# A change to a kernel

A Trainium2 kernel in raw Bass. Each change is traced through the code before it is run; then its result is given, and at the end why.

## The inputs

From the reference program:

~~~python
D_MODEL = 1024
BATCH = 1
SEQ = 1024
DEPTH = 1
HEAD_DIM = 64
ATTN_GROUPS = ((128, 1), (512, 4), (2048, 16))
HEADS_PER_GROUP = 4
N_ATTN_HEADS = HEADS_PER_GROUP * len(ATTN_GROUPS)
ATTN_WIDTH = N_ATTN_HEADS * HEAD_DIM
ATTN_OUT_WIDTH = HEADS_PER_GROUP * HEAD_DIM
LRU_WIDTH = D_MODEL
LRU_BLOCKS = 16
LRU_BLOCK_WIDTH = LRU_WIDTH // LRU_BLOCKS
LRU_C = 8.0
CONV_WIDTH = 4
N_EXPERTS = 16
CAPACITY_FACTOR = 2
EXPERT_FF = 2 * D_MODEL
ROPE_THETA = 10000.0
NORM_EPS = 1e-6
NEG_INF = -1e30
IN_WIDTH = 3 * ATTN_WIDTH + 2 * LRU_WIDTH + 2 * D_MODEL
IN_SPLITS = (ATTN_WIDTH, 2 * ATTN_WIDTH, 3 * ATTN_WIDTH, 3 * ATTN_WIDTH + LRU_WIDTH,
             3 * ATTN_WIDTH + 2 * LRU_WIDTH, 3 * ATTN_WIDTH + 2 * LRU_WIDTH + D_MODEL)
kernel_name = 'hybrid_dilated_attn_rglru_ec_moe_block'
~~~

The reference program's inputs, by name, type and shape:

~~~text
x: float32 [1, 1024, 1024]
c: float32 [1, 1024]
positions: int32 [1, 1024]
w_ada: float32 [1, 1024, 6144]
b_ada: float32 [1, 6144]
norm1_w: float32 [1, 1024]
w_in: float32 [1, 1024, 6400]
q_norm_w: float32 [1, 12, 64]
k_norm_w: float32 [1, 12, 64]
conv_w: float32 [1, 4, 1, 1024]
conv_b: float32 [1, 1024]
lru_w_a: float32 [1, 2, 16, 64, 64]
lru_b_a: float32 [1, 2, 1024]
lru_w_x: float32 [1, 2, 16, 64, 64]
lru_b_x: float32 [1, 2, 1024]
lru_lambda: float32 [1, 2, 1024]
w_attn_branch: float32 [1, 256, 1024]
w_lru_branch: float32 [1, 1024, 1024]
w_out: float32 [1, 1024, 1024]
norm2_w: float32 [1, 1024]
w_router: float32 [1, 1024, 16]
w_gate: float32 [1, 16, 1024, 2048]
w_up: float32 [1, 16, 1024, 2048]
w_down: float32 [1, 16, 2048, 1024]
~~~

## The kernel

This version passes the check below. Parts that the changes do not touch are left out, as marked.

~~~python
from contextlib import ExitStack
import numpy as np
import concourse.bass as bass
from concourse import mybir
P = 128
F32 = mybir.dt.float32
F32R = mybir.dt.float32r
I32 = mybir.dt.int32
U32 = mybir.dt.uint32
ALU = mybir.AluOpType
ACT = mybir.ActivationFunctionType
AX = mybir.AxisListType
D = 1024
T = 1024
KC = D // P
TT = T // P
HALF = 512
HD = 64
GROUPS = 3
ROWS = 32
# ... lines 21 to 29 left out
RAW = 3
# ... lines 31 to 41 left out
C_EPS = C_ONE + 1
# ... lines 43 to 54 left out
C_GROUP = C_ROW0 + TT
C_SLOT = C_GROUP + E
# ... lines 57 to 108 left out
class Build:
# ... lines 110 to 114 left out
        self.items = {}
        counts = {"ada": 0, "split": 0, "pe": 0}
        self.freed_by = []
        for kind, n, reader in self.plan:
# ... lines 119 to 134 left out
        self.split_ready = self.sem("split_ready")
        self.pair_done = self.sem("pair_done")
# ... lines 137 to 141 left out
        self.hi = self.sb("hi_ring", [P, 2, D], F32R, ctx)
        self.lo = self.sb("lo_ring", [P, 2, D], F32R, ctx)
# ... lines 144 to 147 left out
    def sem(self, name):
        return self.ctx.enter_context(self.nc.semaphore(name))
# ... lines 150 to 162 left out
        if kind in ("v", "ga", "gl"):
# ... lines 164 to 172 left out
        if kind in ("lru", "vv"):
# ... lines 174 to 177 left out
    def fetch_count(self, sp, total):
        while self.issued < total:
            u = self.issued
            k, m, _ = self.plan[u]
            if u >= RAW:
                group, count = self.freed_by[u - RAW]
# ... lines 184 to 208 left out
        if kind in ("lru", "vv"):
# ... lines 210 to 213 left out
    def shaped(self, ring, kind, slot):
        if kind == "v":
            return ring[:, slot, :].rearrange("p (c n) -> p c n", c=4)
        if kind in ("lru", "vv"):
            return ring[:, slot, :].rearrange("p (c n) -> p c n", c=2)
        if kind == "out":
            return ring[:, slot, :]
        return ring[:, slot, :].rearrange("p (c n) -> p c n", c=KC)
    def split_high(self, act, kind, n, i):
        k = self.items[(kind, n)] + i
        if (kind, n) == ("vv", 2):
            n = 0
        self.arrived(act, kind, n)
        if k >= 2:
            act.wait_ge(self.pair_done, k - 1)
        self.nc.scalar.activation(self.shaped(self.hi, kind, k % 2), self.item(kind, n, i),
                                  ACT.Copy).then_inc(self.hi_ready, 1)
    def split_low(self, dve, kind, n, i):
        k = self.items[(kind, n)] + i
        if (kind, n) == ("vv", 2):
            n = 0
        dve.wait_ge(self.hi_ready, k + 1)
        self.nc.vector.tensor_tensor(self.shaped(self.lo, kind, k % 2), self.item(kind, n, i),
                                     self.shaped(self.hi, kind, k % 2).bitcast(F32),
                                     ALU.subtract).then_inc(self.split_ready, 1)
    def project(self, out2, kind, n, i, moving_hi, moving_lo, halves=(0, 1)):
        k = self.items[(kind, n)] + i
        self.nc.tensor.wait_ge(self.split_ready, k + 1)
        whi, wlo = (self.shaped(r, kind, k % 2) for r in (self.hi, self.lo))
        for half in halves:
            cols = slice(half * HALF, (half + 1) * HALF)
            for c in range(KC):
                for w, a in ((whi, moving_hi), (whi, moving_lo), (wlo, moving_hi)):
                    last = self.nc.tensor.matmul(out2[:, cols], w[:, c, :], a[:, c, cols],
                                                 start=(c == 0 and w is whi and a is moving_hi),
                                                 stop=(c == KC - 1 and w is wlo))
        if 1 in halves:
            last.then_inc(self.pair_done, 1)
        return last
FIRST_COLS, LATER_COLS = slice(0, P), slice(P, T)
class Chain:
    def __init__(self, eng, sem, n=0):
        self.eng, self.sem, self.n = eng, sem, n
# ... lines 257 to 260 left out
def out_high(b, act, g, n):
    b.arrived(act, "out", n)
    b.nc.scalar.activation(g.h_hi[:, 2 * n:2 * n + 2, :], b.unit("out", n), ACT.Copy).then_inc(b.out_hi, 1)
def out_low(b, dve, g, n, parts=(0, 1)):
    dve.wait_ge(b.out_hi, n + 1)
    if len(parts) == 2:
        b.nc.vector.tensor_tensor(g.h_lo[:, 2 * n:2 * n + 2, :], b.unit("out", n),
                                  g.h_hi[:, 2 * n:2 * n + 2, :].bitcast(F32), ALU.subtract).then_inc(b.out_read, 1)
# ... lines 269 to 292 left out
        at = 2 * ada_columns(u) + i
        last = b.nc.tensor.matmul(ps_mod[:, at:at + 1], acc[:, u % 2, i * P:(i + 1) * P],
                                  ones_col, start=True, stop=True)
    last.then_inc(acc_free, 1)
def stage_front(b, g):
# ... lines 298 to 303 left out
    with ExitStack() as ctx:
# ... lines 305 to 309 left out
        v_ps, v_read, link, mod_ready = b.sem("v_ps"), b.sem("v_read"), b.sem("dve_link"), b.sem("mod_ready")
# ... lines 311 to 317 left out
        h_hi, h_lo, pool_link = b.sem("h_hi"), b.sem("h_lo"), b.sem("pool_link")
# ... lines 319 to 372 left out
        def _(act):
# ... lines 374 to 388 left out
            for t in range(TT):
# ... lines 390 to 394 left out
                nc.scalar.activation(std[:, t:t + 1], ss[:, t:t + 1], ACT.Sqrt, scale=1.0 / D,
                                     bias=const[:, C_EPS:C_EPS + 1]).then_inc(x_std, 1)
            for i in range(2):
                b.split_high(act, "qk", 0, i)
            for t in range(TT // 2, TT):
# ... lines 400 to 402 left out
                for dst, c in ((xt_six[:, 4:6, tile], 0), (xt_two[:, :, tile], 2)):
                    nc.scalar.activation(dst, bank[:, c:c + 2, :], ACT.Copy).then_inc(xt_read_act, 1)
            act.wait_ge(xt_read, dve_reads(TT - 1))
            act.wait_ge(xt_read_act, act_reads(TT - 1))
            for c in range(KC):
                if c == KC - 2:
                    act.wait_ge(folded, 256)
                    act.wait_ge(h_lo, 2)
                    nc.scalar.activation(sin[:, :], angle[:, :], ACT.Sin, scale=const[:, C_SIGN:C_SIGN + 1]).then_inc(trig, 1)
                    nc.scalar.activation(cos[:, :], angle[:, :], ACT.Abs).then_inc(trig, 1)
                    act.wait_ge(trig, 2)
                    nc.scalar.activation(cos[:, :], cos[:, :], ACT.Sin, scale=-1.0,
                                         bias=const[:, C_PI2:C_PI2 + 1]).then_inc(trig, 1)
                act.wait_ge(mod1_ready, c // 2 + 1)
                nc.scalar.activation(g.h_hi[:, c, :], x_t(c), ACT.Identity, scale=mod[:, 8 + c:9 + c],
                                     bias=mod[:, c:c + 1]).then_inc(h_hi, 1)
            b.split_high(act, "qk", 1, 0)
            for j in range(n_qk):
                act.wait_ge(b.pair_done, item(j) + 1)
# ... lines 422 to 427 left out
                nc.scalar.activation(raw_qk[:, j % 2, :], proj_out(j), ACT.Identity,
                                     scale=par_a[:, w:w + 1]).then_inc(sq_ready, 1)
                if j == 0:
                    for at in (0, ROWS):
                        nc.scalar.activation(head_rows[at:at + ROWS, :, :],
                                             const[at:at + ROWS, C_ID + at:C_ID + at + n_heads].unsqueeze(2).to_broadcast(
                                                 [ROWS, n_heads, HD]), ACT.Copy).then_inc(rstd_hi, 1)
                    nc.scalar.activation(head_rows[2 * ROWS:P, :, :],
                                         const[2 * ROWS:P, C_ID:C_ID + n_heads].unsqueeze(2).to_broadcast(
                                             [P - 2 * ROWS, n_heads, HD]), ACT.Copy).then_inc(rstd_hi, 1)
                    nc.scalar.activation(r_split[2 * ROWS:P, :],
                                         const[2 * ROWS:P, C_ID:C_ID + 1].to_broadcast([P - 2 * ROWS, T]),
                                         ACT.Copy).then_inc(rstd_hi, 1)
# ... lines 441 to 450 left out
            def v0_out(t):
                act.wait_ge(v_ps, t + 1)
                nc.scalar.activation(g.v0[:, t, :], ps_a[:, t % 4, 0:UNIT], ACT.Copy).then_inc(v_read, 1)
# ... lines 454 to 458 left out
            for h in range(2):
                nc.scalar.activation(rstd[:, halves[h]], ps_s[ROWS * h:ROWS * (h + 1), h, :], ACT.Sqrt,
                                     bias=const[0:ROWS, C_EPS:C_EPS + 1]).then_inc(std_ready, 1)
            for t in range(3, V0_TILES):
# ... lines 463 to 465 left out
                if t == lag - 4:
                    act.wait_ge(inverted, 1)
                    nc.scalar.activation(r_split[0:ROWS, :], rstd[:, :], ACT.Copy).then_inc(rstd_hi, 1)
            b.split_high(act, "vv", 0, 1)
            for i in range(2):
                b.split_high(act, "vv", 1, i)
            for t in range(4):
                act.wait_ge(v_ps, V0_TILES + t + 1)
# ... lines 474 to 479 stand in the diff
        @block.gpsimd
        def _(pool):
# ... lines 482 to 503 left out
        def _(dve):
# ... lines 505 to 538 left out
            def modulate(c):
                dve.wait_ge(h_hi, c + 1)
                chain(nc.vector.tensor_scalar(x_t(c), x_t(c), mod[:, 8 + c:9 + c], mod[:, c:c + 1], ALU.mult, ALU.add))
                nc.vector.tensor_tensor(g.h_lo[:, c, :], x_t(c), g.h_hi[:, c, :].bitcast(F32), ALU.subtract).then_inc(h_lo, 1)
# ... lines 543 to 589 left out
            for m in range(V0_TILES - lag):
                normalise(m)
                b.split_low(dve, "vv", 0, m)
            for k, (r, m, t) in enumerate(vv_steps):
                if V0_TILES - lag + k < n_spread:
                    normalise(V0_TILES - lag + k)
                if (r, m, t) in ((0, 0, 3), (0, 1, 3)):
                    b.split_low(dve, "vv", 1, m)
                if (r, m, t) in ((1, 2, 3), (1, 3, 3)):
# ... lines 599 to 604 stand in the diff
            nc.vector.scalar_tensor_tensor(out=mod[:, 32:40], in0=mod[:, 32:40], scalar=1.0,
                                           in1=par_a[:, A_N2:A_N2 + 8], op0=ALU.add,
                                           op1=ALU.mult).then_inc(mod_ready, 1)
        @block.tensor
        def _(pe):
# ... lines 610 to 656 left out
            def first_two(c):
                pe.wait_ge(h_lo, c + 1)
                for i in range(2):
                    k = item(i)
                    pe.wait_ge(b.split_ready, k + 1)
                    whi, wlo = (b.shaped(r, "qk", k % 2) for r in (b.hi, b.lo))
# ... lines 663 to 666 left out
                    if c == KC - 1:
                        last.then_inc(b.pair_done, 1)
# ... lines 669 to 707 left out
            for part in range(2):
                pe.wait_ge(b.split_ready, k + part + 1)
# ... lines 710 to 713 left out
            for t in range(V0_TILES):
# ... lines 715 to 718 left out
                if t == V0_TILES - 2:
# ... lines 720 to 722 left out
                    first_part.then_inc(b.pair_done, 1)
# ... lines 724 to 726 left out
                if t == V0_TILES - 1:
                    v0_part(t, 1)
                    pe.wait_ge(v_ps, V0_TILES)
                    pe.sem_inc(b.pair_done, 1)
# ... lines 731 to 735 left out
            for k, (r, m, t) in enumerate(vv_steps):
                if t == 0:
                    pe.wait_ge(b.split_ready, vv_item(m) + 1)
                first, final = m == (0, 2)[r], m == vv_last[r]
# ... lines 740 to 751 left out
                if final:
                    last.then_inc(v_ps, 1)
                    if t == 3 and r == 1:
                        pe.wait_ge(v_ps, V0_TILES + 4 * r + 4)
                        pe.sem_inc(b.pair_done, 1)
                elif t == 3 and (r, m) not in ((0, 2), (0, 3)):
                    last.then_inc(b.pair_done, 1)
# ... lines 759 to 761 left out
                    ada_sum(b, pe, {1: 21, 3: 22, 5: 23}[m], acc, g.acc_free, ps_mod, const[:, C_ONE:C_ONE + 1])
def stage_attention(b, g):
# ... lines 764 to 770 stand in the diff
        t_ps, t_read_act, t_read_dve = b.sem("t_ps"), b.sem("t_read_act"), b.sem("t_read_dve")
# ... lines 772 to 777 stand in the diff
        prob_t = [own_t[:, 0, :], own_t[:, 1, :], spare_t[:, 0, :], spare_t[:, 1, :]]
        own0 = b.sb("own0", [P, 2, 2, 2, TT], ctx=ctx)
# ... lines 780 to 783 left out
        ps_s, ps_e = g.ps_proj[:, 0:3, :], g.ps_proj[:, 3, :]
        ps_x, ps_y = (g.ps_proj[:, n:n + 2, :].rearrange("p a n -> p (a n)") for n in (0, 2))
# ... lines 786 to 791 stand in the diff
        row12, row0 = const[:, C_ROW12:C_ROW0], const[:, C_ROW0:C_GROUP]
        spread_bank = lambda h, n: (ps_t, ps_o)[n // 2][:, n % 2, :] if h else ps_e
        block = ctx.enter_context(nc.Block())
        def window(m):
            first, end = max(0, P * m - HD), min(T, P * m + P + HD)
            at = first - (P * m - HD)
# ... lines 798 to 802 left out
        def _(pe):
            def scores(k):
                h, m = steps[k]
                tile, keys1 = slice(m * P, (m + 1) * P), slice(m // 2 * WINDOW, (m // 2 + 1) * WINDOW)
                at, end, first, last_key = window(m)
# ... lines 808 to 813 left out
                score(0, 2, ps_s[:, 2, 0:P], tile).then_inc(s_ps, 1)
# ... lines 815 to 817 left out
                score(0, 1, ps_s[:, 0, WINDOW:HALF], keys1).then_inc(s_ps, 1)
                pe.wait_ge(s_ps, 3 * k + 1)
                score(1, 2, ps_s[:, 2, P:2 * P], tile).then_inc(s_ps, 1)
            def transpose(u):
# ... lines 822 to 826 left out
                for n, (at, _, _) in enumerate(blocks0(m)):
                    nc.tensor.transpose(ps_t[:, 0, n * P:(n + 1) * P], prob[:, u % SCORED, at:at + P], ident)
                for n in range(2, 5):
                    last = nc.tensor.transpose(flat_t[:, n * P:(n + 1) * P], prob[:, u % SCORED, n * P:(n + 1) * P], ident)
                last.then_inc(t_ps, 1)
            def values(k):
                h, m = steps[k]
                heads = [slice((2 * h + s) * HD, (2 * h + s + 1) * HD) for s in range(2)]
                pe.wait_ge(t_read_act, 2 * k + 2)
                pe.wait_ge(t_read_dve, 2 * k + 2)
                if k >= 2:
                    pe.wait_ge(o_read, k - 1)
                tiles = [(g.v0[:, m + n, :], rows) for n, (_, *rows) in enumerate(blocks0(m))]
                tiles += [(v, (0, P)) for v in (g.v12[:, 2 * (m // 2), :], g.v12[:, 2 * (m // 2) + 1, :], g.v12[:, m, UNIT:])]
# ... lines 841 to 854 stand in the diff
                nc.tensor.matmul(ps_e[:, WINDOW:WINDOW + P], to12, wide[:, 0, 0:P], start=True, stop=True).then_inc(made, 1)
            def join_spread(h, n):
                pe.wait_ge(fed, 3 * h + 3)
                if h:
# ... lines 859 to 864 stand in the diff
                for i in range(4):
                    for s in range(2):
                        at = s * TT + 4 * (n % 2) + i
                        last = nc.tensor.matmul(spread_bank(h, n)[HD * s:HD * (s + 1), i * P:(i + 1) * P],
                                                by[:, at:at + 1].to_broadcast([P, HD]), ident, start=True, stop=True)
                last.then_inc(made, 1)
            parts = [lambda: join_out(0), lambda: None, lambda: join_back(0)] + [lambda n=n: join_spread(0, n) for n in range(4)]
# ... lines 872 to 877 stand in the diff
                        values(k - 2)
                    transpose(2 * k - 1)
                if 0 <= k - JOIN_AT - 1 < len(parts):
# ... lines 881 to 894 stand in the diff
                h, m = steps[u // 2]
                at, end, _, _ = window(m)
                p = prob[:, u % SCORED, :]
                act.wait_ge(max0, u + 1)
                nc.scalar.activation(p[:, at:end], p[:, at:end], ACT.Exp, scale=-1.0, bias=own0[:, h, 0, u % 2, m:m + 1],
                                     accum_out=own0[:, h, 1, u % 2, m:m + 1])
                act.wait_ge(max12, u + 1)
                nc.scalar.activation(p[:, WINDOW:KEYS], p[:, WINDOW:KEYS], ACT.Exp, scale=-1.0,
                                     bias=own12[:, h, 0, u % 2, m:m + 1],
                                     accum_out=own12[:, h, 1, u % 2, m:m + 1]).then_inc(p_ready, 1)
            def evacuate(u):
                act.wait_ge(t_ps, u + 1)
# ... lines 907 to 912 stand in the diff
            for u in range(n_units):
                softmax(u)
# ... lines 915 to 926 stand in the diff
            def maximum(u):
                h, m = steps[u // 2]
                at, end, _, _ = window(m)
                p, s = prob[:, u % SCORED, :], u % 2
                dve.wait_ge(s_ps, 3 * (u // 2) + 3)
                if u >= SCORED:
                    dve.wait_ge(t_ps, u - SCORED + 1)
# ... lines 934 to 944 left out
                dve.sem_inc(s_read, 1)
# ... lines 946 to 949 left out
                nc.vector.tensor_copy(prob_t[u % 4][:, HALF:KEYS], flat_t[:, HALF:KEYS]).then_inc(t_read_dve, 1)
            def keep(k):
# ... lines 952 to 958 stand in the diff
            two = lambda ap: ap.rearrange("p (q r) -> p q r", q=2)
            def join_out(h):
# ... lines 961 to 964 left out
                dve.sem_inc(fed, 1)
            def join_gap(h):
# ... lines 967 to 977 left out
                dve.sem_inc(gap_ready, 1)
            def join_back(h):
# ... lines 980 to 992 left out
                dve.sem_inc(fed, 1)
            def join_scale(h):
# ... lines 995 to 1002 left out
                dve.sem_inc(fed, 1)
            def join_mix(h, n):
                dve.wait_ge(made, 6 * h + 3 + n)
                dve.wait_ge(o_read, TT * (h + 1))
# ... lines 1007 to 1010 left out
                part = out12(h)[:, cols]
                nc.vector.tensor_tensor(part, part, spread_bank(h, n), ALU.mult).then_inc(mixed, 1)
# ... lines 1013 to 1016 left out
            for k in range(len(steps) + 1):
# ... lines 1018 to 1022 left out
                    maximum(2 * k + 1)
                if k:
                    evacuate(2 * k - 1)
# ... lines 1026 to 1032 stand in the diff
                    parts[k - JOIN_AT - 1]()
            keep(len(steps) - 1)
            join_out(1)
# ... lines 1036 to 1043 stand in the diff
    dve.wait_ge(b.pair_done, b.items[("xy", j)] + 1)
    y = g.area[:, (8 + j % 2) * T:(9 + j % 2) * T]
    w = lambda tap: g.par_b[:, B_CW + KC * tap + j:B_CW + KC * tap + j + 1]
    link(b.nc.vector.tensor_scalar(y, x, w(2), g.par_b[:, B_CB + j:B_CB + j + 1], ALU.mult, ALU.add))
    for tap, dst, src in ((0, y[:, 2:T], x[:, 0:T - 2]), (1, y[:, 1:T], x[:, 0:T - 1]), (3, y[:, 0:T - 1], x[:, 1:T])):
        ins = b.nc.vector.scalar_tensor_tensor(out=dst, in0=src, scalar=w(tap), in1=dst, op0=ALU.mult, op1=ALU.add)
        if tap < 3:
            link(ins)
    ins.then_inc(g.conv_done, 1)
def stage_lru(b, g):
# ... lines 1054 to 1060 stand in the diff
        link_act = b.sem("lru_link_act")
        wg = lambda j: g.acc[:, j % 2, :].rearrange("p (w n) -> p w n", n=P)
        recur, inp, decay, root, xc = (g.area[:, 2 * n * T:2 * (n + 1) * T].rearrange("p (a n) -> p a n", a=2)
                                       for n in range(5))
        crossed = b.sb("crossed", [P, 2, T], ctx=ctx)
        block_rows = [slice(0, HD), slice(HD, P)]
        DECAY, INPUT = 0, 1
        small = b.sb("small", [P, 4, 16], ctx=ctx)
        c4, c2n, half_bias = b.sb("c4", [P, 16], ctx=ctx), b.sb("c2n", [P, 16], ctx=ctx), b.sb("hb", [P, 32], ctx=ctx)
        ps_x, ps_y = g.ps_proj[:, 0:2, :], g.ps_proj[:, 2:4, :]
        ps_ga, ps_gx = b.ps("ps_gate_a", [P, 2, HALF], ctx), b.ps("ps_gate_x", [P, 2, HALF], ctx)
        flat = lambda t: t[:, :, :].rearrange("p a n -> p (a n)")
# ... lines 1073 to 1075 left out
        F, B = 0, 1
# ... lines 1077 to 1098 left out
                    gate_weights(j + 1)
        @block.scalar
        def _(act):
# ... lines 1102 to 1108 stand in the diff
                nc.scalar.activation(recur[:, way, :], flat(ps_ga), ACT.Tanh, scale=0.5,
                                     bias=half_bias[:, k:k + 1]).then_inc(sem[tanh], 1)
                if j:
                    act.wait_ge(sem[last_read], j)
                nc.scalar.activation(inp[:, way, :], flat(ps_gx), ACT.Tanh, scale=0.5,
                                     bias=half_bias[:, 16 + k:17 + k]).then_inc(sem[tanh], 1)
# ... lines 1115 to 1127 stand in the diff
                    b.split_high(act, "xy", j + 2, i)
                elif j + 2 == KC:
                    b.split_high(act, "ga", 0, i)
                elif i == 0:
                    b.split_high(act, "gl", 0, 0)
            for j in range(KC):
# ... lines 1134 to 1137 left out
                if j + 1 == KC:
                    act.wait_ge(sem["lru_done"], KC - 1)
                    act.wait_ge(b.pair_done, b.items[("ga", 0)] + 1)
                    nc.scalar.activation(g.gate(0), flat(ps_x), ACT.Tanh, scale=0.5).then_inc(g.gate_tanh, 1)
                for way in (F, B):
                    nc.scalar.activation(root[:, way, :], root[:, way, :], ACT.Sqrt).then_inc(sem["sqrt"], 1)
# ... lines 1144 to 1146 left out
            act.wait_ge(b.pair_done, b.items[("ga", 0)] + 2)
            nc.scalar.activation(g.third_gate, flat(ps_y), ACT.Tanh, scale=0.5).then_inc(g.gate_tanh, 1)
        @block.vector
        def _(dve):
            link = g.dve_chain = Chain(dve, g.dve_chain.sem, g.dve_chain.n)
            def conv_of(j):
                if j >= 2:
                    dve.wait_ge(sem["lru_done"], j - 1)
                conv(b, g, dve, link, j, flat(ps_x))
            def before_root(j, way, tanh):
# ... lines 1157 to 1171 stand in the diff
            link(nc.vector.reciprocal(s, s))
            link(nc.vector.tensor_tensor(s, e, s, ALU.mult))
            link(nc.vector.tensor_tensor(s2, s, s, ALU.mult))
            link(nc.vector.tensor_scalar(q, s2, 1.0 / 17, None, ALU.mult))
            for n in (15, 13, 11, 9, 7, 5, 3):
                link(nc.vector.scalar_tensor_tensor(out=q, in0=q, scalar=1.0 / n, in1=s2, op0=ALU.add, op1=ALU.mult))
            link(nc.vector.scalar_tensor_tensor(out=q, in0=q, scalar=1.0, in1=s, op0=ALU.add, op1=ALU.mult))
            link(nc.vector.tensor_scalar(q, q, 2.0, None, ALU.mult))
            link(nc.vector.tensor_scalar(s, par[:, B_LAM:B_LAM + 16], -1.0, 0.0, ALU.mult, ALU.max))
            link(nc.vector.tensor_tensor(q, q, s, ALU.add))
            link(nc.vector.tensor_scalar(c4[:, :], q, -4.0, None, ALU.mult))
# ... lines 1183 to 1189 stand in the diff
                elif j + 2 == KC:
                    b.split_low(dve, "ga", 0, i)
                elif i == 0:
                    b.split_low(dve, "gl", 0, 0)
            for j in range(KC):
                if j + 1 < KC:
                    conv_of(j + 1)
                next_item(j, 0)
# ... lines 1198 to 1209 stand in the diff
                    b.split_low(dve, "gl", 0, 1)
                dve.wait_ge(sem["scan_f"], j + 1)
                link(nc.vector.tensor_tensor(h, h, inp[:, B, :], ALU.add))
                dve.wait_ge(sem["gelu_done"], j + 1)
                nc.vector.tensor_tensor(g.lru_t[:, j, :], g.lru_t[:, j, :], h, ALU.mult).then_inc(sem["lru_done"], 1)
        @block.tensor
        def _(pe):
# ... lines 1217 to 1225 left out
            def second_gate(chunks):
                k = b.items[("ga", 0)] + 1
                pe.wait_ge(b.split_ready, k + 1)
                whi, wlo = (b.shaped(ring, "ga", k % 2) for ring in (b.hi, b.lo))
                for c in chunks:
                    for h in range(2):
                        cols = slice(h * HALF, (h + 1) * HALF)
                        for m, (w, a) in enumerate(((whi, g.h_hi), (whi, g.h_lo), (wlo, g.h_hi))):
                            last = nc.tensor.matmul(ps_y[:, h, :], w[:, c, :], a[:, c, cols],
                                                    start=(c == 0 and m == 0), stop=(c == KC - 1 and m == 2))
                    if c == KC - 1:
                        last.then_inc(b.pair_done, 1)
# ... lines 1238 to 1251 stand in the diff
                pe.wait_ge(sem["tanh_f"], 2 * j + 2)
                gates(j, B, "gates_b")
            second_gate(range(2, KC))
            pe.wait_ge(g.gate_tanh, 1)
            b.project(flat(ps_x), "gl", 0, 0, g.h_hi, g.h_lo)
            pe.wait_ge(g.gate_tanh, 2)
            b.project(flat(ps_y), "gl", 0, 1, g.h_hi, g.h_lo, halves=(0,))
def merge_parts(b, g, ctx):
# ... lines 1260 to 1275 left out
    flat = lambda t: t[:, :, :].rearrange("p a n -> p (a n)")
# ... lines 1277 to 1286 left out
    def piece_free(eng, k):
        if k >= 2 and k % 2 == 0:
            eng.wait_ge(piece_done, k // 2)
        elif k >= 2:
            eng.wait_ge(b.pair_done, lru_item(k - 2) + 1)
    def leave(eng, step, banks, copy):
        o, h = steps[step]
        for n in banks:
            if n < 3:
                eng.wait_ge(step_ps, 3 * step + n + 1)
            else:
                eng.wait_ge(b.pair_done, lru_item(KC * step + KC - 1) + 1)
            copy(g.merged[:, 4 * o + n, h * HALF:(h + 1) * HALF], ps_b[:, n, :])
    def merge_sync(sp):
        b.fetch_count(sp, len(b.plan))
    def merge_scalar(act):
        copy = lambda dst, src: nc.scalar.activation(dst, src, ACT.Copy).then_inc(left_act, 1)
        def tanh(p):
            act.wait_ge(b.pair_done, item(p) + 1)
            if p >= 4:
                act.wait_ge(merged_done, 2 * (p // 4) - 1 + p % 2)
            for cols in (FIRST_COLS, LATER_COLS) if p == n_gates - 1 else (slice(0, T),):
                nc.scalar.activation(gate(p)[:, cols], gate_out(p)[:, cols], ACT.Tanh, scale=0.5).then_inc(gate_tanh, 1)
        for k in range(n_pieces):
# ... lines 1311 to 1315 left out
            nc.scalar.activation(piece_hi[:, k % 2, :], piece(k), ACT.Copy).then_inc(piece_hi_ready, 1)
            if k and k % KC == 0:
                leave(act, k // KC - 1, (0, 1), copy)
        def attn_high(n, h):
            if n == h == 0:
                act.wait_ge(b.pair_done, lru_item(n_pieces - 1) + 1)
            else:
                act.wait_ge(branch_ps, 2 * n + h)
            if h == 0:
                act.wait_ge(attn_in, 16 * (n + 1))
                nc.scalar.activation(wa_hi[:, :, :], w_attn[:, :, :], ACT.Copy).then_inc(attn_hi_ready, 1)
            nc.scalar.activation(piece_hi[:, :, :], attn_half(h), ACT.Copy).then_inc(attn_hi_ready, 1)
# ... lines 1328 to 1350 left out
    def merge_vector(dve):
# ... lines 1352 to 1367 left out
        def gated(c, cols=slice(0, T), part=0):
            p = 4 * (c // 2) + 2 + c % 2
            dve.wait_ge(gate_tanh, p + 1 + part)
# ... lines 1371 to 1379 left out
        def add(c, cols=slice(0, T), part=0):
            p = 4 * (c // 2) + c % 2
            dve.wait_ge(lru_gated, c + 1 + part)
# ... lines 1383 to 1434 left out
    def merge_tensor(pe):
        b.project(gate_out(3), *gate_of(3), g.h_hi, g.h_lo, halves=(1,))
        for k in range(n_pieces):
            step, c = divmod(k, KC)
            if k % 2 == 0:
                pe.wait_ge(b.split_ready, lru_item(k) + 1)
            pe.wait_ge(piece_lo_ready, k + 1)
            whi, wlo = (b.shaped(r, "lru", lru_item(k) % 2)[:, c % 2, :] for r in (b.hi, b.lo))
# ... lines 1443 to 1451 left out
            last.then_inc(piece_done if k % 2 == 0 else b.pair_done, 1)
# ... lines 1453 to 1480 left out
        pe.wait_ge(b.split_ready, k + 1)
        whi, wlo = (b.shaped(r, "gl", k % 2) for r in (b.hi, b.lo))
# ... lines 1483 to 1490 left out
        last.then_inc(b.pair_done, 1)
# ... lines 1492 to 1497 left out
def out_parts(b, g, ctx, out, h2_dram):
# ... lines 1499 to 1504 left out
    sem = {n: b.sem("out_" + n) for n in names}
# ... lines 1506 to 1513 left out
    part, group_sum = b.sb("router_part", [P, P], ctx=ctx), g.const[:, C_GROUP:C_SLOT]
# ... lines 1515 to 1569 left out
    def out_scalar(act):
        def row(r):
            act.wait_ge(sem["rows_ps"], ROW_ORDER.index(r) + 1)
            for h, bank in enumerate(row_banks(r)):
                nc.scalar.activation(rows(r)[:, h * HALF:(h + 1) * HALF], bank, ACT.Copy,
                                     scale=0.5 if r == 0 else 1.0).then_inc(sem["rows_ready"], 1)
# ... lines 1576 to 1606 left out
        for t in range(TT):
# ... lines 1608 to 1614 left out
            nc.scalar.activation(stat[:, t % 2, 1:2], stat[:, t % 2, 3:4], ACT.Sqrt, scale=1.0 / D,
                                 bias=stat[:, t % 2, 4:5]).then_inc(sem["std"], 1)
# ... lines 1617 to 1655 left out
        chain = g.dve_chain = Chain(dve, g.dve_chain.sem, g.dve_chain.n)
# ... lines 1657 to 1725 left out
        chain(nc.vector.scalar_tensor_tensor(out=picked_out, in0=ranks, scalar=slot, in1=token, op0=ALU.is_equal,
                                             op1=ALU.mult, accum_out=token_f[:, :]))
# ... lines 1728 to 1843 left out
TURNS = {2: 0, 4: 1, 7: 2, 8: "x", 9: 3}
# ... lines 1845 to 1857 left out
    kind, q = TILES[t]
# ... lines 1859 to 1865 left out
def stage_experts(b, g, out, h2_dram, before):
    nc, d = b.nc, b.dram
    with ExitStack() as ctx:
# ... lines 1869 to 1876 left out
        h_hi, h_lo = b.sb("moe_h_hi", [P, 4, 4, P], F32R, ctx), b.sb("moe_h_lo", [P, 4, 4, P], F32R, ctx)
# ... lines 1878 to 1900 left out
        at = {name: t for t, name in enumerate(TILES)}
# ... lines 1902 to 1933 left out
        def _(act):
# ... lines 1935 to 1940 left out
            def turn(count, what):
                src, hi, _ = turn_view(what)
# ... lines 1943 to 1957 left out
            def expert(e, first=False, last=False):
                turns = FIRST_TURNS if first else TURNS
                for t, (kind, q) in enumerate(TILES):
                    if first and t == CHOICE_AFTER:
                        sorted_lists()
                    if t in turns and not (last and turns[t] == "x"):
                        count = turns_before(e, turns[t], first) + 1
# ... lines 1965 to 1975 left out
        def _(dve):
# ... lines 1977 to 1983 left out
            def turn(count, what):
                src, hi, lo = turn_view(what)
# ... lines 1986 to 2000 left out
            def expert(e, last=False):
                for t, (kind, q) in enumerate(TILES):
                    if kind == "up":
                        hide(e, t, q)
                    if t in TURNS and not (last and TURNS[t] == "x"):
                        count = turns_before(e, TURNS[t]) + 1
# ... lines 2007 to 2119 left out
        def _(pe):
# ... lines 2121 to 2145 left out
            def split_ready(e, t, halves, first):
# ... lines 2147 to 2220 left out
        g.area = flat_tiles[:, ring_end:]
        g.h_hi, g.h_lo = b.sb("h_hi", [P, KC, T], F32R), b.sb("h_lo", [P, KC, T], F32R)
# ... lines 2223 to 2247 left out
            g.lru_t = b.sb("lru_t", [P, KC, T], ctx=mixer)
# ... lines 2249 to 2269 left out
~~~

## The check

Each version is built for the chip and then run in the instruction-level simulator with its race detector on. The run must end, and the outputs must be finite and agree with the reference within bounds. A version can fail by a data race, a semaphore race, a deadlock, NaN or inf, wrong values, a read of memory that it has not written, or a refusal by the build. The simulator fills memory that was never written with NaN and refuses most reads of bytes that still belong to an earlier tile.

## Change 1, to the kernel above

~~~diff
--- before.py
+++ after.py
@@ -474,6 +474,7 @@
                 nc.scalar.activation(g.v12[:, t, :], ps_a[:, t, :], ACT.Copy).then_inc(v_read, 1)
             for i in range(2):
                 b.split_high(act, "vv", 2, i)
+            b.split_high(act, "xy", 0, 0)
             for t in range(4):
                 act.wait_ge(v_ps, V0_TILES + 4 + t + 1)
                 nc.scalar.activation(g.v12[:, 4 + t, :], ps_a[:, t, :], ACT.Copy).then_inc(v_read, 1)
@@ -599,6 +600,7 @@
                     b.split_low(dve, "vv", 2, m - 2)
                 if (r, m, t) in ((0, 0, 1), (0, 2, 1), (1, 4, 1)):
                     ada_unit(b, dve, chain, {0: 21, 2: 22, 4: 23}[m], acc, g.acc_free, cact)
+            b.split_low(dve, "xy", 0, 0)
             dve.wait_ge(g.acc_free, 24)
             chain(nc.vector.tensor_tensor(mod[:, 16:48], ps_mod[:, 16:48], par_a[:, A_BADA + 16:A_BADA + 48],
                                           ALU.add))
@@ -764,7 +766,11 @@
     nc = b.nc
     steps = [(h, m) for h in range(2) for m in range(TT)]
     n_units = 2 * len(steps)
-    SCORED, JOIN_AT, SPLIT_AT = 3, TT, (5, 11)
+    SCORED, JOIN_AT = 3, TT
+    SPLIT_AT = {5: (0, 1), 19: (1, 0)}
+    FILL = [10, 8, 5, 5, 5, 5, 5, 5, 6, 6, 6, 6, 0, 8, 8, 8]
+    HALF_FILL = 3 * KC
+    LEAVE_AT = {14: 0, 15: 1, 23: 2}
     with ExitStack() as ctx:
         s_ps, s_read = b.sem("s_ps"), b.sem("s_read")
         max0, max12, p_ready = b.sem("max0_ready"), b.sem("max12_ready"), b.sem("p_ready")
@@ -772,6 +778,7 @@
         pv_done, o_read = b.sem("pv_done"), b.sem("o_read")
         fed, made, gap_ready, gap_exp = b.sem("join_fed"), b.sem("join_made"), b.sem("join_gap"), b.sem("join_exp")
         mixed = b.sem("join_mixed")
+        fill_done, fill_out = b.sem("fill_done"), b.sem("fill_out")
         prob = b.sb("prob", [P, SCORED, KEYS], ctx=ctx)
         own_t = b.sb("prob_t", [P, 2, KEYS], ctx=ctx)
         spare_t = b.raw[:, b.order[("xy", 2)] % RAW, 0:2 * KEYS].rearrange("p (s n) -> p s n", s=2)
@@ -786,6 +793,9 @@
         ps_t = b.ps("ps_t", [P, 2, HALF], ctx)
         ps_o = b.ps("ps_o", [P, 2, HALF], ctx)
         const = g.const
+        out_of = lambda k: ps_o[:, 0, k % 2 * 2 * P:(k % 2 + 1) * 2 * P]
+        fill_bank = lambda part: ps_e if part == 1 else ps_o[:, 1, :]
+        fill_place = lambda part: g.area[:, (6, 4)[part // 2] * T + part % 2 * HALF:(6, 4)[part // 2] * T + (part % 2 + 1) * HALF]
         flat_t = ps_t[:, :, :].rearrange("p a n -> p (a n)")
         ident = const[:, C_ID:C_ID + P]
         to0, to12 = const[:, C_TO0:C_TO12], const[:, C_TO12:C_ROW12]
@@ -841,14 +851,34 @@
                 for n, (v, (first, end)) in enumerate(tiles):
                     for s in range(2):
                         at = 0 if n < 2 else P
-                        last = nc.tensor.matmul(ps_o[HD * s:HD * (s + 1), k % 2, at:at + P], v[first:end, heads[s]],
+                        last = nc.tensor.matmul(out_of(k)[HD * s:HD * (s + 1), at:at + P], v[first:end, heads[s]],
                                                 prob_t[(2 * k + s) % 4][first:end, n * P:(n + 1) * P],
                                                 start=n in (0, 2), stop=n in (1, 4))
                 last.then_inc(pv_done, 1)
+            def fill(first, count):
+                for i in range(first, first + count):
+                    part, at = divmod(i, HALF_FILL)
+                    k = b.items[("xy", 0)] + part // 2
+                    if at == 0:
+                        pe.wait_ge(b.split_ready, k + 1)
+                        if part >= 2:
+                            pe.wait_ge(fill_out, (1, 3)[part - 2])
+                    c, m = divmod(at, 3)
+                    whi, wlo = (b.shaped(r, "xy", k % 2) for r in (b.hi, b.lo))
+                    w, a = ((whi, g.h_hi), (whi, g.h_lo), (wlo, g.h_hi))[m]
+                    last = nc.tensor.matmul(fill_bank(part), w[:, c, :], a[:, c, part % 2 * HALF:(part % 2 + 1) * HALF],
+                                            start=(at == 0), stop=(at == HALF_FILL - 1))
+                    if at == HALF_FILL - 1:
+                        last.then_inc(fill_done, 1)
+                        if part % 2:
+                            pe.wait_ge(fill_done, part + 1)
+                            pe.sem_inc(b.pair_done, 1)
             def join_out(h):
                 pe.wait_ge(fed, 3 * h + 1)
                 if h:
                     pe.wait_ge(mixed, 4)
+                else:
+                    pe.wait_ge(fill_out, 2)
                 nc.tensor.matmul(ps_e[:, 0:WINDOW], to0, wide[:, 0, :], start=True, stop=True).then_inc(made, 1)
             def join_back(h):
                 pe.wait_ge(fed, 3 * h + 2)
@@ -859,6 +889,7 @@
                     pe.wait_ge(t_read_act, n_units)
                     pe.wait_ge(t_read_dve, n_units)
                     pe.wait_ge(o_read, len(steps))
+                    pe.wait_ge(fill_out, 4)
                 elif n:
                     pe.wait_ge(mixed, n)
                 by = small[:, 5 + n // 2, :]
@@ -872,6 +903,7 @@
             for k in range(len(steps) + 1):
                 if k < len(steps):
                     scores(k)
+                    fill(sum(FILL[:k]), FILL[k])
                 if k:
                     transpose(2 * k - 2)
                     if k >= 2:
@@ -881,14 +913,13 @@
                     parts[k - JOIN_AT - 1]()
             values(len(steps) - 1)
             pe.wait_ge(s_read, n_units)
-            b.project(ps_x, "xy", 0, 0, g.h_hi, g.h_lo, (0,))
+            b.project(ps_x, "xy", 1, 0, g.h_hi, g.h_lo, (0,))
             join_out(1)
-            b.project(ps_x, "xy", 0, 0, g.h_hi, g.h_lo, (1,))
+            b.project(ps_x, "xy", 1, 0, g.h_hi, g.h_lo, (1,))
             join_back(1)
-            b.project(ps_y, "xy", 0, 1, g.h_hi, g.h_lo, (0,))
+            b.project(ps_y, "xy", 1, 1, g.h_hi, g.h_lo, (0,))
             for n in range(4):
                 join_spread(1, n)
-            b.project(ps_y, "xy", 0, 1, g.h_hi, g.h_lo, (1,))
         @block.scalar
         def _(act):
             def softmax(u):
@@ -907,6 +938,11 @@
                 if u >= 4:
                     act.wait_ge(pv_done, u // 2 - 1)
                 nc.scalar.activation(prob_t[u % 4][:, 0:HALF], ps_t[:, 0, :], ACT.Copy).then_inc(t_read_act, 1)
+            def leave(part):
+                act.wait_ge(fill_done, part + 1)
+                if part == 0:
+                    act.wait_ge(s_ps, 3 * TT)
+                nc.scalar.activation(fill_place(part), fill_bank(part), ACT.Copy).then_inc(fill_out, 1)
             def join_gap(h):
                 act.wait_ge(gap_ready, h + 1)
                 nc.scalar.activation(small[:, 2, :], small[:, 2, :], ACT.Exp).then_inc(gap_exp, 1)
@@ -915,12 +951,15 @@
                 if u:
                     evacuate(u - 1)
                 if u in SPLIT_AT:
-                    b.split_high(act, "xy", 0, SPLIT_AT.index(u))
+                    b.split_high(act, "xy", *SPLIT_AT[u])
+                if u in LEAVE_AT:
+                    leave(LEAVE_AT[u])
                 if u == 2 * (JOIN_AT + 2):
                     join_gap(0)
             evacuate(n_units - 1)
+            leave(3)
+            b.split_high(act, "xy", 1, 1)
             join_gap(1)
-            b.split_high(act, "xy", 1, 0)
         @block.vector
         def _(dve):
             chain = g.dve_chain = Chain(dve, g.dve_chain.sem, g.dve_chain.n)
@@ -952,7 +991,7 @@
                 h, m = steps[k]
                 dve.wait_ge(pv_done, k + 1)
                 both = g.area[:, 0:4 * T].rearrange("p (n t) -> p n t", t=T)[:, h::2, :]
-                nc.vector.tensor_copy(both[:, :, m * P:(m + 1) * P], ps_o[:, k % 2, 0:2 * P].rearrange("p (n q) -> p n q", n=2)
+                nc.vector.tensor_copy(both[:, :, m * P:(m + 1) * P], out_of(k).rearrange("p (n q) -> p n q", n=2)
                                       ).then_inc(o_read, 1)
             by_tile = lambda ap: ap.rearrange("p (t r) -> p t r", t=TT)
             there, top, gaps, dens, total, scale, scale12 = (small[:, n, :] for n in range(7))
@@ -1026,7 +1065,7 @@
                     if k >= 2:
                         keep(k - 2)
                 if 2 * k - 1 in SPLIT_AT:
-                    b.split_low(dve, "xy", 0, SPLIT_AT.index(2 * k - 1))
+                    b.split_low(dve, "xy", *SPLIT_AT[2 * k - 1])
                 if k == JOIN_AT:
                     join_out(0)
                 if 0 <= k - JOIN_AT - 1 < len(parts):
@@ -1036,8 +1075,9 @@
             join_gap(1)
             join_back(1)
             join_scale(1)
-            conv(b, g, dve, chain, 0, ps_x)
-            b.split_low(dve, "xy", 1, 0)
+            b.split_low(dve, "xy", 1, 1)
+            dve.wait_ge(fill_out, 2)
+            conv(b, g, dve, chain, 0, g.area[:, 6 * T:7 * T])
             for n in range(4):
                 join_mix(1, n)
 def conv(b, g, dve, link, j, x):
@@ -1054,7 +1094,7 @@
     nc, d = b.nc, b.dram
     with ExitStack() as ctx:
         names = ["gate_in0", "gate_in1", "crossed0", "crossed1", "gates_f", "gates_b",
-                 "tanh_f", "tanh_b", "half_tanh", "ix", "sqrt", "w_f", "w_b", "u_f", "u_b",
+                 "tanh_f", "tanh_b", "ix", "sqrt", "weighted", "driven",
                  "scan_f", "lru_done", "gelu_done", "lam_exp", "decay"]
         sem = {n: b.sem("lru_" + n) for n in names}
         sem["conv_done"] = g.conv_done
@@ -1102,7 +1142,7 @@
             link = Chain(act, link_act)
             def gelu(j):
                 act.wait_ge(b.pair_done, item(j, 1) + 1)
-                nc.scalar.activation(g.lru_t[:, j, :], flat(ps_y), ACT.Gelu_apprx_tanh).then_inc(sem["gelu_done"], 1)
+                nc.scalar.activation(g.lru_t[:, j, :], flat(ps_y) if j else g.area[:, 4 * T:5 * T], ACT.Gelu_apprx_tanh).then_inc(sem["gelu_done"], 1)
             def direction(j, way, gates, tanh, last_read):
                 k = KC * way + j
                 act.wait_ge(sem[gates], j + 1)
@@ -1115,13 +1155,11 @@
                 act.wait_ge(sem[tanh], 2 * j + 1)
                 link(nc.scalar.activation(decay[:, way, :], recur[:, way, :], ACT.Exp, scale=c4[:, k:k + 1],
                                           bias=c4[:, k:k + 1]))
-                nc.scalar.activation(root[:, way, :], recur[:, way, :], ACT.Tanh, scale=c2n[:, k:k + 1],
-                                     bias=c2n[:, k:k + 1]).then_inc(sem["half_tanh"], 1)
-                act.wait_ge(sem["half_tanh"], 2 * j + way + 1)
+                link(nc.scalar.activation(root[:, way, :], recur[:, way, :], ACT.Tanh, scale=c2n[:, k:k + 1],
+                                          bias=c2n[:, k:k + 1]))
             link(nc.scalar.activation(small[:, 0, :], par[:, B_LAM:B_LAM + 16], ACT.Abs))
             nc.scalar.activation(small[:, 0, :], small[:, 0, :], ACT.Exp, scale=-1.0).then_inc(sem["lam_exp"], 1)
             gelu(0)
-            b.split_high(act, "xy", 1, 1)
             act.wait_ge(sem["decay"], 1)
             def next_item(j, i):
                 if j + 2 < KC:
@@ -1157,15 +1195,15 @@
                 dve.wait_ge(sem[tanh], 2 * j + 2)
                 nc.vector.scalar_tensor_tensor(out=inp[:, way, :], in0=inp[:, way, :], scalar=1.0,
                                                in1=xc[:, j % 2, :], op0=ALU.add, op1=ALU.mult).then_inc(sem["ix"], 1)
-            def after_root(j, way, w, u):
+            def after_root(j, way):
                 dve.wait_ge(sem["sqrt"], 2 * j + way + 1)
                 nc.vector.scalar_tensor_tensor(out=root[:, way, :], in0=decay[:, way, :], scalar=1.0,
-                                               in1=root[:, way, :], op0=ALU.add, op1=ALU.mult).then_inc(sem[w], 1)
-                dve.wait_ge(sem[w], j + 1)
+                                               in1=root[:, way, :], op0=ALU.add, op1=ALU.mult).then_inc(sem["weighted"], 1)
+                dve.wait_ge(sem["weighted"], 2 * j + way + 1)
                 dve.wait_ge(sem["ix"], 2 * j + way + 1)
                 nc.vector.scalar_tensor_tensor(out=inp[:, way, :], in0=inp[:, way, :], scalar=0.5,
-                                               in1=root[:, way, :], op0=ALU.mult, op1=ALU.mult).then_inc(sem[u], 1)
-                dve.wait_ge(sem[u], j + 1)
+                                               in1=root[:, way, :], op0=ALU.mult, op1=ALU.mult).then_inc(sem["driven"], 1)
+                dve.wait_ge(sem["driven"], 2 * j + way + 1)
             e, s, s2, q = (small[:, n, :] for n in range(4))
             dve.wait_ge(sem["lam_exp"], 1)
             link(nc.vector.tensor_scalar(s, e, 2.0, None, ALU.add))
@@ -1183,7 +1221,6 @@
             link(nc.vector.tensor_scalar(c2n[:, :], q, 2.0, None, ALU.mult))
             nc.vector.tensor_scalar(half_bias[:, :], par[:, B_BA:B_BA + 32], 0.5, None,
                                     ALU.mult).then_inc(sem["decay"], 1)
-            b.split_low(dve, "xy", 1, 1)
             def next_item(j, i):
                 if j + 2 < KC:
                     b.split_low(dve, "xy", j + 2, i)
@@ -1198,12 +1235,12 @@
                 before_root(j, F, "tanh_f")
                 next_item(j, 1)
                 before_root(j, B, "tanh_b")
-                after_root(j, F, "w_f", "u_f")
+                after_root(j, F)
                 h = xc[:, j % 2, :]
                 dve.wait_ge(sem["ix"], 2 * j + 2)
                 nc.vector.tensor_tensor_scan(h, decay[:, F, :], inp[:, F, :], 0.0, ALU.mult,
                                              ALU.add).then_inc(sem["scan_f"], 1)
-                after_root(j, B, "w_b", "u_b")
+                after_root(j, B)
                 back = inp[:, B, ::-1]
                 link(nc.vector.tensor_tensor_scan(back, decay[:, B, ::-1], back, 0.0, ALU.mult, ALU.add))
                 if j + 1 == KC:
@@ -1238,14 +1275,18 @@
             for j in range(KC):
                 kind, n = ("xy", j + 1) if j + 1 < KC else ("ga", 0)
                 pe.wait_ge(sem["conv_done"], j + 1)
-                b.project(flat(ps_x), kind, n, 0, g.h_hi, g.h_lo)
+                if j:
+                    b.project(flat(ps_x), kind, n, 0, g.h_hi, g.h_lo)
                 pe.wait_ge(sem[f"gate_in{j % 2}"], 64 * (j // 2 + 1))
                 pe.wait_ge(sem[f"crossed{j % 2}"], 32 * (j // 2 + 1))
                 if j:
                     pe.wait_ge(sem["tanh_b"], 2 * j)
                 gates(j, F, "gates_f")
-                pe.wait_ge(sem["gelu_done"], j + 1)
-                if j + 1 < KC:
+                if j:
+                    pe.wait_ge(sem["gelu_done"], j + 1)
+                if j == 0:
+                    b.project(flat(ps_y), kind, n, 1, g.h_hi, g.h_lo, (1,))
+                elif j + 1 < KC:
                     b.project(flat(ps_y), kind, n, 1, g.h_hi, g.h_lo)
                 else:
                     second_gate(range(0, 2))
~~~

### Trace

1. Hunks in order.
- Front: ACT `split_high` and DVE `split_low` of ("xy",0,0) move here; `hi`/`lo` ring, `pair_done`.
- Attention constants `SPLIT_AT`, `FILL`, `HALF_FILL` = 24, `LEAVE_AT`; semaphores `fill_done`, `fill_out`.
- `out_of(k)`: both PV outputs in `ps_o` bank 0, columns 0:256 or 256:512. `fill_bank`: `ps_e` for part 1, otherwise `ps_o` bank 1. `fill_place`: `area` 6T:7T, 4T:5T.
- PE: `values` writes `out_of(k)`; new `fill`; `fill_out` waits in `join_out`, `join_spread`; tail projects ("xy",1).
- ACT: `leave`, new split points. DVE: `keep` reads `out_of(k)`; `conv` reads `area` 6T:7T.
- LRU: semaphores merged into `weighted`, `driven`; `half_tanh` becomes `link`; `gelu(0)` reads `area` 4T:5T; j == 0 projections trimmed.

2. Front split. With K = `items[("xy",0)]`, the split waits `pair_done >= K-1`, the count of item K-2. If the vv round-1 items directly precede K, that is the first ("vv",2) item, counted at `elif t == 3`. `split_low` of K comes after the `vv_steps` loop, so no PE step of that loop depends on it. The plan order is left out; no cycle shows in the printed lines.

3. Fill counts. Running sums of `FILL`: 10, 18, 23, 28, 33, 38, 43, 48, 54, 60, 66, 72, 72, 80, 88, 96 = 4 × 24. Part 0 starts at k=0 and ends at k=3 (i=23). Part 1 starts at k=3, ends at k=7. Part 2 covers k=8 to 11, part 3 k=13 to 15. Parts 0, 1 use item K; parts 2, 3 use K+1. `pair_done` rises after parts 1 and 3, each behind `pe.wait_ge(fill_done, part + 1)`, giving K+1 and K+2. The tail adds K+3 at `halves=(1,)` of ("xy",1,0); LRU j=0 adds K+4.

4. Cycles in the fill waits.
- Part 2 (PE k=8) waits `split_ready >= K+2`: split at ACT u=5, DVE k=3. It also waits `fill_out >= 1`: `leave(0)` at u=14 needs `s_ps >= 24` (scores 0 to 7, issued at k=7) and `evacuate(13)`, i.e. `transpose(13)` at PE k=7. All earlier than k=8.
- `join_out(0)` at PE k=9 waits `fill_out >= 2`: `leave(1)` at u=15 follows `evacuate(14)`; `transpose(14)` is issued at k=8 after the fill of step 3's part 2 start, which is met.
- ("xy",1,0) = K+2 at u=19 waits `pair_done >= K+1`, given at k=7.
- Part 3 (k=13) waits `fill_out >= 3`: `leave(2)` at u=23 follows `evacuate(22)`; `transpose(22)` is at k=12, where `FILL` is 0.
- `leave(3)` and split K+3 need `fill_done >= 4`, `pair_done >= K+2`, both from k=15.
No deadlock. `fill_out` is incremented only by ACT, `fill_done` only by PE.

5. Values in the shared bank. Does `start` of `values(k)` spoil the other half? The Trainium skill, "PSUM — Partial Sum Buffer", states that a first matmul clears the written-bits of the bank, not the data. Groups n=0..1 and n=2..4 finish inside one `values` call, s=0 and s=1 use different quadrants, and the other half is finished data that nothing accumulates onto. The sums survive. The fill groups sit alone in `ps_o` bank 1; for part 1 in `ps_e` (k=3 to 7), the joins start at k=9, and `ps_s` is banks 0 to 2.

6. Two engines on `ps_o` bank 0. Before the change `values(k)` wrote bank `k % 2` after `pe.wait_ge(o_read, k - 1)`, i.e. after `keep(k-2)` of the same bank. Now `keep(k-1)` reads the same bank that `values(k)` writes. Does anything order them?
- `values(1)`: issued at PE iteration 3, writes columns 256:512, all four quadrants. Waits: `t_read_act >= 4`, `t_read_dve >= 4`; no `o_read` wait since k < 2.
- `keep(0)`: DVE iteration 2, reads columns 0:256, placed after `evacuate(2 * k - 1)` = `evacuate(3)`, then `if k >= 2: keep(k - 2)`. `t_read_dve` reaches 4 at `evacuate(3)`, before `keep(0)`, so this wait orders nothing.
- Other PE waits before `values(1)` at iteration 3: `scores(3)`, `fill`, `transpose(4)`. `transpose(4)` needs `softmax(4)`, thus `maximum(4)`; the place of `maximum(2 * k)` is left out, but the printed `maximum(2 * k + 1)` precedes `keep` in the same iteration, so iteration 2's maxima come before `keep(0)`. The waits of `scores` and `transpose` are left out; `scores(3)` can only depend on the reads of scores 2 (`maximum(4)`, `maximum(5)`), again before `keep(0)`. The fill at k=3 waits only `split_ready >= K+1`, met in the front.
- Middle: `values(7)` at PE iteration 9 waits `o_read >= 6`, which covers `keep(5)`; `keep(6)` reads the other half. Here `join_out(0)` comes after `values(7)` in the iteration, so its `fed` wait is too late.
- Last: `values(15)` waits `o_read >= 14`, covering `keep(13)`, and `t_read_dve >= 32` from `evacuate(31)`, which precedes `keep(14)`.
The same skill page states that a TensorE write and a VectorE read on one bank × quadrant collide even at disjoint columns, and that guarding goes by bank. `keep(k-1)` and `values(k)` are unordered in every trip from k=1: a bank conflict.

7. `ps_o` bank 1. Part 2 writes after `fill_out >= 1`, part 3 after `fill_out >= 3`; `join_spread(1, n)` writes after `fill_out >= 4`. `leave` reads after `fill_done`. Ordered. `ps_e`: `leave(1)` precedes `join_out(0)` by `fill_out >= 2`; earlier readers of that bank belong to the front block.

8. `fill_place`. `leave(0)` waits `s_ps >= 24` before overwriting 6T:6T+512, and `leave(2)` writes 4T:4T+512 at u=23 while h=1 scores still run. The layout of q and k in `area` is left out, so this is not decided. `conv` reads 6T:7T after `fill_out >= 2`. In the LRU, `decay` is 4T:6T and `root` 6T:8T: `gelu(0)` reads 4T:5T, and `decay[:, F]` is written later behind `gates_f`. The removed `gelu_done` wait for j=0 came after `gates(j, F)`, so it never covered that write; DVE's `decay` signal depends on `lam_exp`, not on `gelu_done`. An explicit order from `gelu(0)` to that same-engine write is printed: `act.wait_ge(sem[tanh], 2 * j + 1)` stands before it and waits for a Tanh that ACT issues after `gelu(0)`.

9. Merged semaphores. `weighted` and `driven` rise F then B each trip: j=0 gives 1, 2; j=7 gives 15, 16, matching `2 * j + way + 1`. Each increment is waited on before the next. `link` replaces `half_tanh` with the same wait.

10. Weighing. No deadlock or count error is found. The unordered read and write on `ps_o` bank 0 appears at `values(1)` against `keep(0)`, lacks an ordering on every schedule, and comes before the open point of step 8. The forecast is a data race by PSUM bank conflict; a pass needs a detector that tracks only bytes there.

Verdict before the run: it fails with a data race (chance of passing: 27 in 100).

### Result

The version failed with a data race.

~~~text
PsumBankConflict: PSUM bank conflict (core 0): PE WRITE(ps_o) and the earlier DVE READ(ps_o) both use PSUM bank 6, partitions 0-31, and nothing orders them: the earlier instruction is DVE instruction #320 and engine PE is only synchronized with DVE instructions through #319.
Prior Instruction I-3672 : DVE TensorCopy wait:S[pv_done]>=1 out=[dt.float32@tiles_set+6144:[[16384, 128], [2048, 2], [1, 128]]] in=[dt.float32@ps_o_set:[[1024, 128], [1, 256]]]  update:S[o_read]++1
Current Instruction I-2615 :  PE Matmult wait:S[t_read_dve]>=4 out=[dt.float32@ps_o_set+256:[[1024, 64], [1, 128]]] in=[dt.float32@tiles_set+4096:[[16384, 128], [1, 128]], dt.float32@v_set+256:[[6400, 128], [1, 64]]] start_tensor_calc=True stop_tensor_calc=False tile_size=(128, 64) tile_position=(0, 0) 
  Fi
~~~

## Trying a fix

Step 6 found this. PE's write is the first matmul of `values(1)` (`ps_o_set+256`, `t_read_dve>=4`); DVE #320 is `keep(0)`, and PE is ordered only through #319. `values(k)` must wait for `o_read >= k` from k=1, as `out_of` uses one bank.

~~~diff
--- before.py
+++ after.py
@@ -845,6 +845,6 @@
                 pe.wait_ge(t_read_act, 2 * k + 2)
                 pe.wait_ge(t_read_dve, 2 * k + 2)
-                if k >= 2:
-                    pe.wait_ge(o_read, k - 1)
+                if k:
+                    pe.wait_ge(o_read, k)
                 tiles = [(g.v0[:, m + n, :], rows) for n, (_, *rows) in enumerate(blocks0(m))]
                 tiles += [(v, (0, P)) for v in (g.v12[:, 2 * (m // 2), :], g.v12[:, 2 * (m // 2) + 1, :], g.v12[:, m, UNIT:])]
~~~

`o_read >= k` means `keep(k-1)` has read bank 0 before `values(k)` writes. That keep runs in DVE trip k+1 and needs only transposes and values of PE trip k+1 or earlier, while `values(k)` is in PE trip k+2, so no cycle appears. `keep(k)` waits for `pv_done`, so its increment follows the wait. The remaining risk is a fault hidden so far, chiefly in `fill_place`, whose earlier contents rest on left-out lines. A pass is likelier than not. Chance of passing: 76 in 100.

The patched version passed the check.

The run confirms that `if k: pe.wait_ge(o_read, k)` cures the conflict and that no hidden fault stops the check; it was not run on a chip. The overlap of `values(k)` with `keep(k-1)` is given up. Two statements of the forecast are false: the keeps need "only transposes and values", although `maximum` waits on `s_ps`; and `values(15)` stands after the loop, not in a "PE trip k+2". The layout behind `fill_place` stays unseen.

## Why change 1 failed

The rule comes from the Trainium skill, "PSUM — Partial Sum Buffer": two engines on one bank × quadrant at once collide, even at disjoint columns. Before the change `ps_o[..., k % 2, ...]` protected these lines, since `keep(k-1)` read the other bank.

On a chip, an overlap in time raises `PSUM_COLLISION` (status 1004) and the read mostly returns wrong data; this kernel on a chip is not run.

The trace in hindsight. The forecast was right. Step 6 decided it, with the pair that the message names. Its claim that `scores(3)` "can only depend" on reads before `keep(0)` rested on left-out waits; the message settles it. "Unordered in every trip from k=1" is shown only for k=1: PE's waits on `fed` and `mixed` may order some middle trips, and DVE's `parts` list is left out. Step 2 rested on the unprinted plan order. The doubt of step 8, the `area` layout, concerns lines that the patched version keeps, and its run reported no fault there.

To carry over. When two alternating PSUM buffers are moved from separate banks into column halves of one bank, check that the matmul's wait covers the other engine's most recent read of that bank × quadrant, not only the last read of the same columns.
